# A change to a kernel

A Trainium2 kernel in raw Bass. Each change is traced through the code before it is run; then its result is given, and at the end why.

## The inputs

From the reference program:

~~~python
D_MODEL = 1024
BATCH = 1
SEQ = 256
DEPTH = 2
HEAD_DIM = 64
MLA_HEADS = 8
MLA_Q_RANK = 256
MLA_KV_RANK = 128
MLA_NOPE = 64
MLA_ROPE = 32
MLA_V = 64
DSA_HEADS = 4
IDX_HEADS = 8
IDX_DIM = 32
DSA_TOPK_MAX = 256
DIL_CONFIGS = ((128, 1), (512, 4), (2048, 16))
DIL_HEADS = 4
MIX_WIDTH = (MLA_HEADS + DSA_HEADS + DIL_HEADS) * HEAD_DIM
ROPE_THETA = 500000.0
ROT_HEAD_DIMS = HEAD_DIM // 4
ROT_IDX_DIMS = IDX_DIM // 4
Q_BLOCK = 128
N_GROUPS = 4
EXPERTS_PER_GROUP = 8
TOP_K_IN_GROUP = 2
EXPERT_HIDDEN = 256
DEEPNORM_ALPHA = (2.0 * DEPTH) ** 0.25
DEEPNORM_BETA = (8.0 * DEPTH) ** -0.25
LN_EPS = 1e-5
RMS_EPS = 1e-6
NEG_INF = -1e30
IN_SPLITS = (MLA_Q_RANK, MLA_KV_RANK, MLA_ROPE,
             DSA_HEADS * HEAD_DIM, HEAD_DIM, HEAD_DIM,
             IDX_HEADS * IDX_DIM, IDX_DIM, IDX_HEADS,
             3 * len(DIL_CONFIGS) * DIL_HEADS * HEAD_DIM)
IN_COLS = sum(IN_SPLITS)
GRID_W = 64
CTX_LEN = 256
N_MIXERS = 3
D_FF = 4 * D_MODEL
GLA_HEADS = 4
def setup_inputs(seed=0):
    out = dict(first_inputs(seed))
    for name, value in second_inputs(seed + 1).items():
        if name != "x":
            out[name + "_2"] = value
    return out
def setup_inputs(seed=0):
    import zlib
    import numpy as np
    out = dict(_drawn_inputs(seed))
    spreads = {}
    factors = {'mla_q_norm': 8.0,
     'mla_kv_norm': 8.0,
     'router_group_b': 8.0,
     'router_expert_b': 7.84,
     'gla_b_a2_2': 5.053,
     'gla_norm_2': 23.309,
     'ssd_conv_b_2': 8.0,
     'ssd_d_2': 8.0,
     'ssd_norm_2': 27.277}
    for name, (base, spread) in spreads.items():
        noise = np.random.default_rng([zlib.crc32(name.encode()), seed]).standard_normal(out[name].shape)
        drawn = base * np.exp(spread * noise) if base else spread * noise
        out[name] = __import__('jax').numpy.asarray(drawn.astype(out[name].dtype))
    for name, factor in factors.items():
        out[name] = (out[name] * factor).astype(out[name].dtype)
    return out
~~~

## The kernel

This version passes the check below. Parts that the changes do not touch are left out, as marked.

~~~python
import math
from contextlib import ExitStack
import numpy as np
import concourse.bass as bass
from concourse import mybir
F32 = mybir.dt.float32
F32R = mybir.dt.float32r
I32 = mybir.dt.int32
ALU = mybir.AluOpType
ACT = mybir.ActivationFunctionType
AX = mybir.AxisListType.X
P = 128
D = 1024
KT = D // P
SEQ = 256
TT = SEQ // P
DEPTH = 2
ALPHA = (2.0 * DEPTH) ** 0.25
LN_EPS, RMS_EPS = 1e-5, 1e-6
# ... lines 20 to 27 left out
CHUNK = 512
# ... lines 29 to 76 left out
def bc(ap, axis, n):
    v = ap.unsqueeze(axis)
    shape = list(v.shape)
    shape[axis] = n
    return v.broadcast_to(shape)
class Ring:
# ... lines 83 to 86 left out
    def plan(self, key, bank):
        self.at[key] = (bank, self.uses[bank])
        self.uses[bank] += 1
    def bank(self, key):
        return self.at[key][0]
    def claim(self, eng, key, l=0, step=0):
        b, i = self.at[key]
        eng.wait_ge(self.empty[b], l * self.uses[b] + (i + 1) + step)
    def filled(self, eng, key, l=0, step=0):
        b, i = self.at[key]
        eng.wait_ge(self.full[b], l * self.uses[b] + (i + 2) + step)
    def read(self, eng, key, l=0, step=0):
        b, i = self.at[key]
        eng.wait_ge(self.empty[b], l * self.uses[b] + (i + 2) + step)
    def fill_done(self, ins, key):
        ins.then_inc(self.full[self.at[key][0]], 1)
    def read_done(self, ins, key):
        ins.then_inc(self.empty[self.at[key][0]], 1)
def plan_block1(full, empty):
    r = Ring(full, empty)
    keys = []
# ... lines 108 to 156 left out
def block1(nc, io, c, XA, dram_ada):
    X = XA[:, 0:TT, :]
    with ExitStack() as ctx:
        place = [ctx]
        def sb(name, shape, dt=F32):
            return place[0].enter_context(nc.sbuf_tensor(name, shape, dt))
        def sem(name):
            return ctx.enter_context(nc.semaphore(name))
        ident, tab = c["ident"], c["tab"]
        bank = c["banks"]
# ... lines 167 to 171 left out
        MX = sb("MX", [P, 12, 4])
        SM = sb("SM", [P, 12, 4])
        ST = sb("ST", [P, 64])
# ... lines 175 to 250 left out
        sq_in, sq_out = sem("a_var"), sem("a_std")
# ... lines 252 to 302 left out
        def _(sp):
            for s in full + empty + used + [xs_free, xg_free, combined]:
                sp.sem_inc(s, 1)
            sp.sem_inc(start, 1)
            sp.dma_start(MASK[:], io["masks"]).then_inc(mask_in, 16)
            sp.dma_start(RC[:], io["route"]).then_inc(mask_in, 16)
            with sp.Fori(0, DEPTH, 1) as l:
                for n in range(NCH):
                    if n >= 2:
                        r.filled(sp, last_use[n - 2], l)
                    else:
                        sp.wait_ge((xs_free, xg_free)[n], l + 1)
                    for half in range(2):
                        src, dst = chunk_src(l, n, half)
                        sp.dma_start(dst, src).then_inc(w_in[n % 2], 16)
                sp.wait_ge(o_ready, l + 1)
                def load(q, k, ids, on):
                    sp.wait_ge(used[k], l * QUADS + (TURN_OF[q] + 1))
                    for part in range(1 if k == 2 and q >= MQ else 2):
                        if q < MQ:
                            g0, g1 = (2 * part, 2 * part + 2) if k == 2 else (0, 4)
                            src, dst = piece(k, part, l * NEXP + (4 * q + g0), g0, g1)
                            sp.dma_start(dst, src).then_inc(landed[k], 16)
                        else:
                            for g in range(4):
                                src, dst = piece(k, part, l * NEXP + ids[g], g, g + 1)
                                sp.dma_start(dst, src, cond=on[g]).then_inc(landed[k], 16)
                for k in range(3):
                    load(0, k, None, None)
                for a, o in STEPS_E:
                    ids = on = None
                    if o is not None:
                        if o == MQ:
                            sp.wait_ge(ids_rdy, l + 1)
# ... lines 337 to 350 left out
        def _(pool):
# ... lines 352 to 354 left out
            with pool.Fori(0, DEPTH, 1) as l:
# ... lines 356 to 362 left out
                pool.dma_start(GN[:, 0:QR].unsqueeze(1), io["mla_q_norm"][lay, :].partition_broadcast(P)).then_inc(consts_in, 16)
                pool.dma_start(GN[:, QR:QR + KVR].unsqueeze(1), io["mla_kv_norm"][lay, :].partition_broadcast(P)).then_inc(consts_in, 16)
# ... lines 365 to 369 left out
                pool.dma_start(RB[:, 0:GROUPS].unsqueeze(1), io["router_group_b"][lay, :].partition_broadcast(P)).then_inc(consts_in, 16)
                pool.dma_start(RB[:, GROUPS:].unsqueeze(1),
                               io["router_expert_b"].rearrange("l g e -> l (g e)")[lay, :].partition_broadcast(P)).then_inc(consts_in, 16)
                for n, name in enumerate(("ln1_g", "ln1_b")):
                    pool.dma_start(LN[:, n, :].unsqueeze(1), io[name][lay, :].partition_broadcast(P)).then_inc(ln_in, 16)
# ... lines 375 to 381 left out
                for s in range(2):
                    for a in range(2):
                        for b in range(2):
                            kind = 3 * a + b
                            pool.dma_start(c["acols"][:, lay, 2 * a + b, :, s],
                                           dram_ada.rearrange("l s (a k p) -> l s a p k", k=KT, p=P)[lay, s, kind].rearrange("o p k -> p o k"),
                                           allow_slow_non_contiguous=True).then_inc(acol_in, 16)
# ... lines 389 to 396 left out
                for n, name in enumerate(("ln2_g", "ln2_b")):
                    pool.dma_start(LN[:, n, :].unsqueeze(1), io[name][lay, :].partition_broadcast(P)).then_inc(ln_in, 16)
# ... lines 399 to 703 left out
        def _(act):
# ... lines 705 to 731 left out
            def deviation(l, nth, t):
                act.wait_ge(sq_in, 5 * l + 2 * nth + t + 1)
                c0 = t if nth else 1
                nc.scalar.activation(ST[:, 10 + c0:11 + c0], ST[:, 8 + c0:9 + c0], ACT.Sqrt).then_inc(sq_out, 1)
# ... lines 736 to 739 left out
            with act.Fori(0, DEPTH, 1) as l:
# ... lines 741 to 743 left out
                for n in range(N_IN):
# ... lines 745 to 748 left out
                    if n == 0:
                        act.wait_ge(sq_in, 5 * l + 2)
                        nc.scalar.activation(ST[:, 4:8], ST[:, 0:4], ACT.Sqrt).then_inc(sq_out, 1)
# ... lines 752 to 780 left out
                def weights_of(u):
                    n = (u % 2 + 1) * P
                    act.wait_ge(smax, l * 12 + (u + 1))
                    for h in range(4):
                        last = nc.scalar.activation(PR[:, u % 3, h, 0:n], PR[:, u % 3, h, 0:n], ACT.Exp,
                                                    bias=MX[:, u, h:h + 1], scale=1.0, accum_out=SM[:, u, h:h + 1])
# ... lines 787 to 809 left out
                def high_rows(l, t):
                    act.wait_ge(x_ready, 2 * TT * l + TT + t + 1)
                    nc.scalar.activation(XH[:, t], X[:, t, :].rearrange("p (n k) -> p k n", k=KT), ACT.Copy).then_inc(xh_done, 1)
# ... lines 813 to 835 left out
                def turned(q):
                    key = ("hT", q)
                    copy(l, key, H[q // MQ][:], bank[r.bank(key)][:, 0:2 * P].rearrange("p (f n) -> p f n", f=2))
# ... lines 839 to 861 left out
        def _(v):
# ... lines 863 to 888 left out
            def layer_norm(l, nth, t):
# ... lines 890 to 892 left out
                nc.vector.tensor_scalar(ST[:, 8 + t:9 + t], MV[:, t, 1:2], LN_EPS, None, ALU.add).then_inc(sq_in, 1)
# ... lines 894 to 896 left out
                v.wait_ge(sq_out, 5 * l + 2 * nth + t + 1)
# ... lines 898 to 994 left out
            nc.vector.memset(ST[:, 9:10], 1.0).then_inc(sq_in, 1)
            nc.vector.memset(ABIAS[:], 0.0).then_inc(abias_zero, 1)
            with v.Fori(0, DEPTH, 1) as l:
# ... lines 998 to 1004 left out
                nc.vector.tensor_scalar(ST[:, 0:4], ST[:, 0:4], RMS_EPS, None, ALU.add).then_inc(sq_in, 1)
                v.wait_ge(sq_out, 5 * l + 2)
# ... lines 1007 to 1061 left out
                for u in range(12):
# ... lines 1063 to 1080 left out
                    if u == 9:
# ... lines 1082 to 1085 left out
                        nc.vector.tensor_tensor(DW[:, 0], bc(DW[:, 2, :, 0, :], 2, 3),
                                                MX[:, 4:10, :].rearrange("p (g t) h -> p t g h", g=3), ALU.subtract).then_inc(dilm, 1)
# ... lines 1088 to 1143 left out
                nc.vector.tensor_tensor(RT[:, 1, :, 0:GROUPS], lg, bc(gmax, 2, GROUPS), ALU.subtract).then_inc(rexp_in, 1)
# ... lines 1145 to 1216 left out
def setup(nc, io, c, X):
    ident, snake, ramp, tab = c["ident"], c["snake"], c["ramp"], c["tab"]
    with ExitStack() as ctx:
        def sb(name, shape, dt=F32):
            return ctx.enter_context(nc.sbuf_tensor(name, shape, dt))
# ... lines 1222 to 1233 left out
        def _(sp):
            sp.dma_start(posi[:].unsqueeze(2), io["positions"].rearrange("b (t p) -> p t b", p=P), allow_slow_non_contiguous=True).then_inc(loaded, 16)
            sp.dma_start(freq[:], io["freqs"].partition_broadcast(P)).then_inc(loaded, 16)
            sp.dma_start(ramp[:], io["ramp"].partition_broadcast(P)).then_inc(loaded, 16)
            sp.dma_start(ident[:], io["ident"]).then_inc(loaded, 16)
            sp.dma_start(snake[:], io["snake"]).then_inc(loaded, 16)
            sp.dma_start(X[:], io["x"][0].rearrange("(t p) n -> p t n", p=P)).then_inc(loaded, 16)
            sp.dma_start(vecs[:, :, 0], io["c_2"][0].rearrange("(k p) -> p k", p=P), allow_slow_non_contiguous=True).then_inc(loaded, 16)
            sp.dma_start(vecs[:, :, 1], io["c_ctx_2"].rearrange("(k p) -> p k", p=P), allow_slow_non_contiguous=True).then_inc(loaded, 16)
            sp.wait_ge(loaded, 128)
# ... lines 1244 to 1277 left out
def constants(nc, ctx):
    def sb(name, shape):
        return ctx.enter_context(nc.sbuf_tensor(name, shape, F32))
# ... lines 1281 to 1284 left out
SLOTS = 2
NEGCLAMP = 43.0
GH, GK, GV, GR = 4, 128, 256, 16
# ... lines 1288 to 1296 left out
ADA = 6 * D
class Stage:
    def __init__(self, src, width, last):
        self.src, self.width, self.last = src, width, last
NB = 8
PIECES = 4
# ... lines 1303 to 1310 stand in the diff
        if b + 1 < NB:
            out += [("f1", b + 1, j) for j in range(4)]
        out += [("f2", b, n, kp) for n in range(2) for kp in range(2)]
    return out
def plan_block2(full, empty):
    r = Ring(full, empty)
    keys = []
    def turned(tag):
        return [("uT", tag, k) for k in range(KT)]
    def split(tag, nt):
        return [("uT", tag, s, j) for s in range(nt // 2) for j in range(4)]
    def plan_ffn(i):
        nt = 4 if i == 0 else 2
        sums = 0
        for kind, b, *rest in mlp_steps():
            if kind == "f1":
                r.plan(("f1", i, 4 * b + rest[0]), rest[0] % (2 if nt == 4 else 4))
            elif rest[1] == 1 and (nt == 4 or b == NB - 1):
                for t in range(nt):
                    r.plan(("f2", i, b, rest[0], t), 2 + sums % 6 if nt == 4 else 4 + sums)
                    sums += 1
    keys += split("m0", 4)
    keys += [("ga",)] + [("gl", h, z) for h in range(GH) for z in range(2)]
    keys += [("gq", h) for h in range(GH)] + [("gk", h) for h in range(GH)]
# ... lines 1335 to 1340 left out
    def head_out(h):
        return [("go", h, s) for s in range(2)]
    for n, k in enumerate(keys):
        r.plan(k, n % 8)
# ... lines 1345 to 1347 left out
    for (what, half), heads in zip((("gv", 0), ("gv", 1), ("gg", 0), ("gg", 1)), beside):
        for n, k in enumerate(along(what, half, range(4))):
            r.plan(k, 1 + n)
        for k in heads:
# ... lines 1352 to 1360 stand in the diff
        r.plan(("uT", "m1", s, j), b)
    keys = [("dt",), ("dtT",)]
    conv = []
# ... lines 1364 to 1370 left out
    keys += conv
    for n, k in enumerate(keys):
        r.plan(k, n % 8)
    def plan_group(g):
        r.plan(("cb", g), g % 2)
        r.plan(("ss", g), 2)
        r.plan(("sz", g), 3)
    plan_group(0)
    for g in range(SG_):
        r.plan(("yo", g), 4 + g % 2)
# ... lines 1381 to 1388 left out
    keys = [("sy", n, t) for n in range(2) for t in range(2)] + split("f1", 2)
# ... lines 1390 to 1396 left out
def plan_chunks(io):
# ... lines 1398 to 1403 left out
    def ffn(i):
        nt = 4 if i == 0 else 2
        for q, (kind, b, *rest) in enumerate(mlp_steps()):
            if q % 4 == 0:
                split = 64 * i + q + 4
# ... lines 1409 to 1441 left out
def block2(nc, io, c, XA, dram_cum, dram_ada):
    with ExitStack() as ctx:
        def sb(name, shape, dt=F32):
            return ctx.enter_context(nc.sbuf_tensor(name, shape, dt))
        def sem(name):
            return ctx.enter_context(nc.semaphore(name))
        ident, snake, bank = c["ident"], c["snake"], c["banks"]
        with ExitStack() as low:
            XLO = low.enter_context(nc.sbuf_tensor("XLO", [P, KT, 2 * SEQ], F32R))
            WLO = low.enter_context(nc.sbuf_tensor("WLO", [P, SLOTS, KT, CHUNK], F32R))
            XHG = low.enter_context(nc.sbuf_tensor("XHG", [P, KT, 2 * SEQ], F32R))
            WHL = low.enter_context(nc.sbuf_tensor("WHL", [P, 2, 1024], F32R))
        UT = sb("UT", [P, KT, 2 * SEQ])
        W = sb("W", [P, SLOTS, KT, CHUNK])
        MB = sb("MB", [P, 2, 2, D])
        LNP = sb("LNP", [P, 2, D])
        NEGM = sb("NEGM", [P, 2, P])
        YI = sb("YI", [P, 2, 256])
        NGC = sb("NGC", [P, 2 * KT])
        GCOL = sb("GCOL", [P, 3, 2, KT])
        FOLD = sb("FOLD", [P, KT, 2])
# ... lines 1463 to 1468 stand in the diff
        ARENA = 26624
        with ExitStack() as mlp:
            def ml(name, shape, dt=F32R):
                return mlp.enter_context(nc.sbuf_tensor(name, shape, dt))
# ... lines 1473 to 1480 left out
        with ExitStack() as conv:
            for name, n in (("ahead_of_XHI", 14336), ("XHI", 4096), ("ahead_of_PHI", 5120), ("PHI", 3072)):
                part = conv.enter_context(nc.sbuf_tensor(name, [P, n], F32R))
# ... lines 1484 to 1486 left out
        with ExitStack() as gla:
            for name, n in (("ahead_of_XHO", 16384), ("XHO", 4096)):
                part = gla.enter_context(nc.sbuf_tensor(name, [P, n], F32R))
            XHO = part[:].rearrange("p (k n) -> p k n", k=KT)
        A_ = sb("ARENA", [P, ARENA])
        cur = [0]
        def carve(n):
            a = cur[0]
            cur[0] += n
            assert cur[0] <= ARENA, cur[0]
            return A_[:, a:a + n]
        QD = carve(2048).rearrange("p (h n) -> p h n", h=GH)
        KD = carve(2048).rearrange("p (h n) -> p h n", h=GH)
        V = carve(4096).rearrange("p (t n) -> p t n", t=4)
        G = carve(4096).rearrange("p (t n) -> p t n", t=4)
        lg = carve(4096)
        LG = lg.rearrange("p (h z n) -> p h z n", h=GH, z=2)
        OT = lg.rearrange("p (h t n) -> p h t n", h=GH, t=4)
        HAT = carve(4096).rearrange("p (b z a n) -> p b z a n", b=2, z=2, a=2)
        KTOK = carve(2048).rearrange("p (b z c n) -> p b z c n", b=2, z=2, c=4)
        AM = carve(1024).rearrange("p (b n) -> p b n", b=2)
        S = carve(512).rearrange("p (z n) -> p z n", z=2)
# ... lines 1509 to 1515 stand in the diff
        def entering(h, s):
            if h % 2 == 0:
                return SRS[:, s]
# ... lines 1519 to 1521 left out
        BDL = carve(2048).rearrange("p (g n) -> p g n", g=SG_)
        CDL = carve(2048).rearrange("p (g n) -> p g n", g=SG_)
        XTOK = carve(8192).rearrange("p (t n) -> p t n", t=4)
        BTOK = carve(2048).rearrange("p (t g n) -> p t g n", t=2, g=SG_)
        SEGW = carve(4096).rearrange("p (b j h n) -> p b j h n", b=2, j=2, h=4)
        CBC = carve(4096).rearrange("p (b z h n) -> p b z h n", b=2, z=2, h=4)
        SEGD = carve(2048).rearrange("p (j z h n) -> p j z h n", j=2, z=2, h=4)
        SSB = carve(512)
        Z = carve(1024).rearrange("p (b t n) -> p b t n", b=2, t=2)
        CDS = A_[0:32, 21760:22272].rearrange("p (z n) -> p z n", z=2)
        DTL = A_[0:2 * SH, 21760:22272]
        XW = MB[:, :, 1, :].rearrange("p b (t n) -> p b t n", t=2)
# ... lines 1534 to 1537 left out
        CW = A_[:, o + 3088:o + 3280].rearrange("p (m k) -> p m k", k=6)
# ... lines 1539 to 1547 left out
        NCUM = sb("NCUM", [P, 2, 64])
# ... lines 1549 to 1555 left out
        landed = [sem(f"b_weights_landed{s}") for s in range(SLOTS)]
# ... lines 1557 to 1569 left out
        ssd_in = sem("b_ssd_small")
        ng_in = sem("b_norm_gain")
        gn_in = sem("b_gate_weights")
        gain_in = sem("b_gla_gain")
# ... lines 1574 to 1580 stand in the diff
        high_done = sem("b_x_high_part")
        dt_hi, dt_lo = sem("b_dt_weights_high"), sem("b_dt_weights_low")
        x_rdy = sem("b_x_ready")
        sq_in, sq_out = sem("b_var"), sem("b_std")
# ... lines 1585 to 1590 left out
        o_rdy = sem("b_gla_out")
# ... lines 1592 to 1605 left out
        go_hi = sem("b_gla_out_high_part")
# ... lines 1607 to 1666 left out
        def _(sp):
            for s in full + empty:
                sp.sem_inc(s, 1)
            sp.sem_inc(start, 1)
            for n, key in enumerate(order):
                if n >= SLOTS:
                    old = order[n - SLOTS]
                    if chunks[old].last is None:
                        sp.wait_ge(part_done, partial.index(old) + 1)
                    elif isinstance(chunks[old].last, int):
                        sp.wait_ge(lo_done, chunks[old].last)
                    else:
                        r.filled(sp, chunks[old].last)
                for half in range(2):
                    if key[0] == "f2":
                        dst = rows_view(n % SLOTS)[:, 2 * half:2 * half + 2, :]
                        src = chunks[key].src[:, 2 * half:2 * half + 2, :]
                    else:
# ... lines 1685 to 1690 stand in the diff
            pool.dma_start(GB2[:], io["gla_b_a2_2"][0].rearrange("z (h p) -> p (z h)", p=P), allow_slow_non_contiguous=True).then_inc(rows_in, 16)
            pool.dma_start(TRI, io["tri"]).then_inc(w2_in, 16)
            pool.dma_start(RST, io["restart"].partition_broadcast(P)).then_inc(w2_in, 16)
            pool.dma_start(NEGM[:], io["neg"]).then_inc(w2_in, 16)
            def ln_load(i, j):
                n = 2 * i + j
                if n:
# ... lines 1698 to 1709 stand in the diff
            pool.wait_ge(w2_zero, 1)
            for z in range(2):
# ... lines 1712 to 1726 stand in the diff
            ln_load(0, 0)
            ln_load(0, 1)
            r.filled(pool, ("f1", 0, 4 * NB - 1))
            for k in range(SCONV):
                pool.dma_start(CVR[k:k + 1, :], io["ssd_conv_w_2"][0, k:k + 1, :]).then_inc(conv_in, 16)
            pool.dma_start(CVR[5:6, :], io["ssd_conv_b_2"][0:1, :]).then_inc(conv_in, 16)
            pool.dma_start(DROW[:, 0, :], io["ssd_dt_bias_2"].rearrange("a z h -> a (z h)")[0, :].partition_broadcast(P)).then_inc(ssd_in, 16)
# ... lines 1734 to 1740 stand in the diff
            pool.dma_start(dram_cum.rearrange("z h n -> h z n"), CDS[:]).then_inc(cum_st, 16)
            pool.wait_ge(cum_st, 16)
            pool.wait_ge(xd_rdy, NX + 2 * SG_)
            r.filled(pool, ("xt", NX + SG_ - 1))
            for g in range(SG_):
# ... lines 1746 to 1748 left out
                for z in range(2):
                    pool.dma_start(CBC[:, g % 2, z], dram_cum[z, 4 * g:4 * g + 4, :].partition_broadcast(P)).then_inc(cbc_in[g % 2], 16)
            ln_load(1, 1)
        @block.tensor
        def _(pe):
            pe.wait_ge(start, 1)
            def weights(key):
                n = number[key]
                pe.wait_ge(landed[n % SLOTS], 32 * (n // SLOTS + 1))
                return W[:, n % SLOTS]
            def mm(key, cols, lhs, rhs, start=True, stop=True, rows=P):
                return nc.tensor.matmul(bank[r.bank(key)][0:rows, cols[0]:cols[1]], lhs, rhs, start=start, stop=stop)
            def turn(key, j, src):
# ... lines 1762 to 1769 stand in the diff
                        ready(k)
                    for t in range(nt):
                        if snaked and t < 2:
                            last = mm(key, (t * P, (t + 1) * P), src(t, k), snake[:])
                        else:
                            last = turn(key, t, src(t, k))
                    r.fill_done(last, key)
            def x_tile(t, k):
                return XA[:, t, k * P:(k + 1) * P]
            def turned_x(tag, nt, snaked, before):
                for s in range(nt // 2):
                    if before is not None:
                        pe.wait_ge(x_rdy, before + 2 * s + 2)
                    for j in range(4):
                        key = ("uT", tag, s, j)
                        r.claim(pe, key)
                        for k in (2 * j, 2 * j + 1):
                            for t in (2 * s, 2 * s + 1):
                                c = 2 * (k % 2) + t % 2
                                if snaked and t < 2:
# ... lines 1790 to 1793 left out
            def out_tile(t, k):
# ... lines 1795 to 1945 left out
            part("gg", 0, (0, 1))
            head_out(0)
            head_states(1)
            part("gg", 0, (2, 3))
            head_out(1)
            part("gg", 1, (0, 1))
            head_pre(2)
            part("gg", 1, (2,))
            head_pre(3)
            part("gg", 1, (3,))
            for t in range(4):
# ... lines 1957 to 1965 stand in the diff
            part("gy", 1, (3,), (0,))
            part("gy", 1, (3,), (1,))
            for t in (2, 3):
                part("gy", 1, range(4), (t,))
# ... lines 1970 to 1976 left out
            turned_x("m1", 4, True, X_LN[0])
            n = number[("dt",)] % SLOTS
# ... lines 1979 to 1981 left out
            for k in range(KT):
                if k % 2 == 0:
                    pe.wait_ge(x_low, 4 + k // 2 + 1)
                for z, (a, x) in enumerate(((PHI[:, 2], XHI), (PHI[:, 2], XLO), (WLO[:, n], XHI))):
# ... lines 1986 to 2120 left out
        def _(act):
# ... lines 2122 to 2125 left out
            def turned(tag, nt, lay, kind):
                for k in range(KT):
                    key = ("uT", tag, k)
                    b = bank[r.bank(key)]
                    r.filled(act, key)
                    if kind is None:
                        last = nc.scalar.activation(UT[:, k, 0:nt * P], b[:, 0:nt * P], ACT.Copy)
                    else:
                        for s in range(nt // 2):
                            last = nc.scalar.activation(UT[:, k, s * SEQ:(s + 1) * SEQ], b[:, s * SEQ:(s + 1) * SEQ], ACT.Identity,
                                                        bias=acols[:, lay, kind, k, s:s + 1], scale=acols[:, lay, kind + 1, k, s:s + 1])
                    r.read_done(last, key)
            def split(tag, s, lay, kind, high):
                for j in range(4):
                    key = ("uT", tag, s, j)
                    r.filled(act, key)
                    for k in (2 * j, 2 * j + 1):
                        last = nc.scalar.activation(high[:, k, s * SEQ:(s + 1) * SEQ], bank[r.bank(key)][:, (k % 2) * SEQ:(k % 2 + 1) * SEQ],
                                                    ACT.Identity, bias=acols[:, lay, kind, k, s:s + 1], scale=acols[:, lay, kind + 1, k, s:s + 1])
                    last.then_inc(high_done, 1)
            def high_parts(i, q0, q1):
                for q, (kind, b, *rest) in tuple(enumerate(STEPS_F))[q0:q1]:
                    if q % 4 == 0:
                        n = number[(kind, i, b)]
                        act.wait_ge(landed[n % SLOTS], 32 * (n // SLOTS + 1))
                    if q >= PIECES:
                        piece_used(act, i, q - PIECES)
                    nc.scalar.activation(piece_view(WPH, q), piece_src(i, q), ACT.Copy).then_inc(hi_done, 1)
            def std(n, a, b):
                act.wait_ge(sq_in, n)
                nc.scalar.activation(ST[:, 16 + a:16 + b], ST[:, a:b], ACT.Sqrt).then_inc(sq_out, 1)
            act.wait_ge(cols_rdy, 1)
            def high_piece(p):
                if p == 0 or gp_chunk(p) != gp_chunk(p - 1):
                    n = gp_chunk(p)
                    act.wait_ge(landed[n % SLOTS], 32 * (n // SLOTS + 1))
                if p >= 4:
                    gp_used(act, p - 4)
                nc.scalar.activation(gp_high(p), gp_raw(p), ACT.Copy).then_inc(g_hi, 1)
# ... lines 2165 to 2173 left out
            for h in range(GH):
                nc.scalar.activation(LSG[:, h, :], LSG[:, h, :], ACT.Ln, bias=1.0).then_inc(lsg_out, 1)
# ... lines 2176 to 2193 left out
            for h in range(GH):
                high_piece(4 + h)
                copy(("gq", h), QD[:, h, :], bank[r.bank(("gq", h))][:, :], scale=GK ** -0.5)
# ... lines 2197 to 2210 left out
            part("gv", 1, range(4))
            high_piece(20)
            key_turns(1)
            for p in (21, 22, 23):
# ... lines 2215 to 2233 stand in the diff
            act.wait_ge(folded, 1)
            for s in range(2):
                for t in (2 * s, 2 * s + 1):
                    std(SQ_LN[0] + t, t, t + 1)
                split("f0", s, 0, 2, UH)
            high_parts(0, PIECES, len(STEPS_F))
            copy(("cw",), CW, bank[r.bank(("cw",))][:, 0:192].rearrange("p (m k) -> p m k", k=6))
            std(SQ_LN[1], 0, 2)
            split("m1", 0, 1, 0, XHI)
            std(SQ_LN[1] + 1, 2, 4)
            n = number[("dt",)]
            act.wait_ge(landed[n % SLOTS], 32 * (n // SLOTS + 1))
            nc.scalar.activation(PHI[:, 2, :, 0:2 * SH], W[:, n % SLOTS, :, 0:2 * SH], ACT.Copy).then_inc(dt_hi, 1)
            split("m1", 1, 1, 0, XHI)
            def conv_high(m):
                n = number[("sc", m // 4)]
                if m % 4 == 0:
                    act.wait_ge(landed[n % SLOTS], 32 * (n // SLOTS + 1))
                if m >= 2:
                    r.filled(act, ("sc", m - 3) if m >= 3 else ("dt",))
                nc.scalar.activation(PHI[:, m % 3], W[:, n % SLOTS, :, (m % 4) * P:(m % 4 + 1) * P], ACT.Copy).then_inc(conv_hi, 1)
# ... lines 2255 to 2273 left out
            for m in range(NX + 2 * SG_ + 1):
# ... lines 2275 to 2282 left out
                if m >= 1:
# ... lines 2284 to 2288 left out
                    bias = CW[:, q, 5:6]
                    if q < NX:
                        nc.scalar.activation(XD[:, q % 2, :].rearrange("p (s n) -> p s n", s=2), acc, ACT.Silu, bias=bias).then_inc(xd_rdy, 1)
                    elif q < NX + SG_:
                        nc.scalar.activation(BDL[:, q - NX, :], acc[:, 0, :], ACT.Silu, bias=bias)
                        nc.scalar.activation(XD[:, q % 2, SEQ:2 * SEQ], acc[:, 1, :], ACT.Silu, bias=bias).then_inc(xd_rdy, 1)
                    else:
                        nc.scalar.activation(CDL[:, q - NX - SG_, :], acc[:, 0, :], ACT.Silu, bias=bias).then_inc(xd_rdy, 1)
# ... lines 2297 to 2310 left out
            def segments(g):
# ... lines 2312 to 2314 left out
                for jt in range(2):
                    it = 1 - jt
                    for h in range(4):
                        col = jt * SH + 4 * g + h
                        nc.scalar.activation(SEGW[:, g % 2, jt, h, it * P:(it + 1) * P], CBC[:, g % 2, jt, h, it * P:(it + 1) * P], ACT.Exp,
                                             bias=NCUM[:, jt, col:col + 1])
# ... lines 2321 to 2336 left out
            def turned_out(g):
# ... lines 2338 to 2340 left out
                for q in range(2):
                    k = 2 * g + q
                    last = nc.scalar.activation(XTOK[:, 2 + q, g * SEQ:(g + 1) * SEQ], b[:, q * SEQ:(q + 1) * SEQ], ACT.Copy,
                                                scale=NGC[:, k:k + 1])
# ... lines 2345 to 2366 left out
        def _(v):
# ... lines 2368 to 2371 left out
            def variances(t0, t1):
# ... lines 2373 to 2376 left out
                nc.vector.tensor_scalar(ST[:, t0:t1], MV[:, t0:t1, 1], LN_EPS, None, ALU.add).then_inc(sq_in, 1)
            def normalize(nsq, t0, t1):
                variances(t0, t1)
                v.wait_ge(sq_out, nsq)
                nc.vector.reciprocal(ST[:, 32 + t0:32 + t1], ST[:, 16 + t0:16 + t1])
                v.drain()
                for t in range(t0, t1):
                    nc.vector.tensor_scalar(XA[:, t, :], XA[:, t, :], MV[:, t, 0:1], ST[:, 32 + t:33 + t],
                                            ALU.subtract, ALU.mult).then_inc(x_rdy, 1)
# ... lines 2386 to 2390 left out
            def lows(tag, s, lay, kind, high, low, done, first):
                sl = slice(s * SEQ, (s + 1) * SEQ)
                for j in range(4):
                    key = ("uT", tag, s, j)
                    v.wait_ge(high_done, first + 4 * s + j + 1)
                    for k in (2 * j, 2 * j + 1):
                        nc.vector.tensor_scalar(UT[:, k, sl], bank[r.bank(key)][:, (k % 2) * SEQ:(k % 2 + 1) * SEQ],
                                                acols[:, lay, kind + 1, k, s:s + 1], acols[:, lay, kind, k, s:s + 1], ALU.mult, ALU.add)
                    v.drain().then_inc(r.empty[r.bank(key)], 1)
# ... lines 2400 to 2406 stand in the diff
                        key = (name, *args, n, t)
                        tmp = TMPR[:, (n * nt + t) % 2, :]
                        r.filled(v, key)
                        if scale is None:
                            last = nc.vector.tensor_tensor(tmp, bank[r.bank(key)][:, :], MB[:, a, t // 2, sl], ALU.mult)
                        else:
                            last = nc.vector.scalar_tensor_tensor(tmp, bank[r.bank(key)][:, :], scale(t), MB[:, a, t // 2, sl], ALU.mult, ALU.mult)
                        r.read_done(last, key)
# ... lines 2415 to 2421 left out
            def last_norm(nth, nsq, nt):
                variances(0, nt)
                v.wait_ge(ln_in, 32 * nth)
                for t in range(nt):
                    nc.vector.scalar_tensor_tensor(XA[:, t, :], XA[:, t, :], MV[:, t, 0:1], LNP[:, 0, :], ALU.subtract, ALU.mult)
                v.wait_ge(sq_out, nsq)
# ... lines 2428 to 2431 left out
            def low_part(i, q):
                v.wait_ge(hi_done, 64 * i + q + 1)
                nc.vector.tensor_tensor(piece_view(WPL, q), piece_src(i, q), piece_view(WPH, q).bitcast(F32),
                                        ALU.subtract).then_inc(lo_done, 1)
            def ffn(i, nt):
# ... lines 2437 to 2451 left out
                def sums(b, n):
# ... lines 2453 to 2455 left out
                    for t in range(nt):
                        key = ("f2", i, b, n, t)
                        r.filled(v, key)
                        r.read_done(nc.vector.tensor_tensor(TMPF[:, t % 2, :], bank[r.bank(key)][:, :], MB[:, 1, t // 2, sl], ALU.mult), key)
# ... lines 2460 to 2462 left out
                        if b == NB - 1:
                            stats(t, n)
                            if n == 1 and t % 2 == 1 and i == 0:
                                normalize(SQ_LN[1] + t // 2, t - 1, t + 1)
                for q, (kind, b, *rest) in enumerate(STEPS_F):
# ... lines 2468 to 2471 left out
                        if q == 1 + nt:
                            last.then_inc(gained, 1)
                    if kind == "f1":
# ... lines 2475 to 2480 stand in the diff
            for s in range(2):
                lows("m0", s, 0, 0, XHG, XLO, g_xlow, 0)
            v.wait_ge(w2_in, 48)
            v.wait_ge(rows_in, 16)
            def gate_logits(h):
                for z in range(2):
                    key = ("gl", h, z)
                    r.filled(v, key)
                    r.read_done(nc.vector.tensor_scalar(LG[:, h, z, :], bank[r.bank(key)][:, :], GB2[:, z * GH + h:z * GH + h + 1],
                                                        None, ALU.add), key)
            def gate_logs(h):
                v.wait_ge(lsg_out, h + 1)
                L = LG[:, h].rearrange("p z n -> p (z n)")
                return nc.vector.scalar_tensor_tensor(L, L, 0.0, LSG[:, h, :], ALU.min, ALU.subtract)
# ... lines 2495 to 2551 left out
            def states(h):
                for n in range(3):
# ... lines 2554 to 2566 left out
                    r.read_done(last, key)
# ... lines 2568 to 2574 left out
            def head_taken(h):
                for s in range(2):
                    key = ("go", h, s)
                    r.filled(v, key)
                    r.read_done(nc.vector.tensor_copy(OT[:, h, 2 * s:2 * s + 2, :],
                                                      bank[r.bank(key)][:, :].rearrange("p (j n) -> p j n", j=2)), key)
            def squares(h):
                for t in range(4):
                    if t % 2 == 0:
# ... lines 2584 to 2607 stand in the diff
            head_hats(1)
            attn_mask(0)
            states(0)
            attn_mask(1)
            head_taken(0)
            states(1)
            head_cums(2)
            squares(0)
            head_hats(2)
# ... lines 2617 to 2642 stand in the diff
                nc.vector.tensor_tensor(FOLD[:], scale, bc(GCOL[:, n, 1, :], 2, 2), ALU.mult)
                v.drain()
                nc.vector.tensor_tensor(shift, shift, FOLD[:], ALU.add)
                nc.vector.tensor_tensor(scale, scale, bc(GCOL[:, n, 0, :], 2, 2), ALU.mult)
                v.drain()
            v.drain().then_inc(folded, 1)
            def gy_between(n, t):
# ... lines 2650 to 2652 left out
                if n == 1 and t % 2 == 1:
                    lows("f0", t // 2, 0, 2, UH, UL, ul_done, 8)
            residual("gy", (), 4, 0, SQ_LN[0], None, gy_between)
            ffn(0, 4)
            lows("m1", 0, 1, 0, XHI, XLO, x_low, 16)
            n = number[("dt",)] % SLOTS
            v.wait_ge(dt_hi, 1)
            nc.vector.tensor_tensor(WLO[:, n, :, 0:2 * SH], W[:, n, :, 0:2 * SH], PHI[:, 2, :, 0:2 * SH].bitcast(F32),
                                    ALU.subtract).then_inc(dt_lo, 1)
# ... lines 2662 to 2665 left out
            def conv_low(m):
                w = (slice(None), number[("sc", m // 4)] % SLOTS, slice(None), slice((m % 4) * P, (m % 4 + 1) * P))
                v.wait_ge(conv_hi, m + 1)
                nc.vector.tensor_tensor(WLO[w], W[w], PHI[:, m % 3].bitcast(F32), ALU.subtract).then_inc(conv_lo, 1)
# ... lines 2670 to 2786 left out
            nc.vector.tensor_tensor(UT[:, :, 0:SEQ], XLO[:, :, 0:SEQ].bitcast(F32), XHI[:, :, 0:SEQ].bitcast(F32), ALU.add).then_inc(x_whole, 1)
# ... lines 2788 to 2802 left out
            v.drain().then_inc(sq_in, 1)
            v.wait_ge(sq_out, SQ_RMS)
# ... lines 2805 to 2822 left out
def hybrid_kernel(nc, io, out):
    with ExitStack() as ctx:
# ... lines 2825 to 2827 left out
        dram_ada = nc.dram_tensor("ada_rows", [DEPTH, 2, ADA], F32, kind="Internal").ap()
# ... lines 2829 to 2837 left out
        def _(sp):
            sp.dma_start(out[0].rearrange("(t p) n -> p t n", p=P), X).then_inc(stored, 16)
            sp.wait_ge(stored, 16)
# ... lines 2841 to 2846 left out
    arrays, io = {}, {}
# ... lines 2848 to 2850 left out
        io[name] = nc.dram_tensor(f"in_{name}", a.shape, _mybir.dt.from_np(a.dtype), kind="ExternalInput").ap()
# ... lines 2852 to 2855 left out
~~~

## The check

Each version is built for the chip and then run in the instruction-level simulator with its race detector on. The run must end, and the outputs must be finite and agree with the reference within bounds. A version can fail by a data race, a semaphore race, a deadlock, NaN or inf, wrong values, a read of memory that it has not written, or a refusal by the build. The simulator fills memory that was never written with NaN and refuses most reads of bytes that still belong to an earlier tile. The race detector takes semaphore waits and drains, with what follows from them, as order. Queue order serves between TensorE's matmuls and transposes, except in the row-tile case below; on another engine it does not order a compute instruction's write after an earlier compute instruction's read, whatever the distance. It also counts as data races, when nothing orders them, two engines on one PSUM bank and 32-partition quadrant, reads included; two matmuls from different row tiles of one tiling mode into one bank and quadrant; and two Pool instructions in which different Q7 cores both read or both write the same 16 partitions, the cores being counted from each operand's start partition. A wait on an engine's compute instruction covers its earlier compute instructions. Most reads of SBUF or PSUM bytes last written under another tensor's name are refused, padding included.

## Change 1, to the kernel above

~~~diff
--- before.py
+++ after.py
@@ -1303,8 +1303,8 @@
 CUM_AT = 8
 TINY = 1e-37
 X_LN = (4, 8, 10, 12)
-SQ_LN = (3, 7, 10, 12)
-SQ_RMS = 9
+SQ_LN = (2, 6, 9, 11)
+SQ_RMS = 8
 def mlp_steps():
     out = [("f1", 0, j) for j in range(4)]
     for b in range(NB):
@@ -1352,9 +1352,11 @@
             r.plan(k, (5, 6, 7, 0)[turn % 4])
             turn += 1
     keys = []
-    keys += turned("o0") + [("gy", n, t) for n in range(2) for t in range(4)] + split("f0", 4)
+    keys += turned("o0") + [("gy", n, t) for n in range(2) for t in range(4)]
     for n, k in enumerate(keys):
-        r.plan(k, n % 8)
+        r.plan(k, (1 + n) % 8)
+    for k, b in zip(split("f0", 4), (1, 2, 3, 4, 0, 5, 6, 7)):
+        r.plan(k, b)
     plan_ffn(0)
     r.plan(("cw",), 0)
     for (s, j), b in zip(((s, j) for s in range(2) for j in range(4)), (0, 1, 6, 7, 2, 3, 4, 5)):
@@ -1463,6 +1465,7 @@
         RMS = sb("RMS", [P, 2, SG_])
         acols = c["acols"]
         GB2 = sb("GB2", [P, 8])
+        REPS = sb("RMS_EPS_COLUMN", [P, 1])
         ST = sb("ST2", [P, 96])
         BN = sb("BN2", [P, 4, 2, 6])
         MV = sb("MV2", [P, 4, 2])
@@ -1509,7 +1512,7 @@
         TRI = carve(256).rearrange("p (z n) -> p z n", z=2)
         RST = carve(512)
         SRS = carve(1536).rearrange("p (s z n) -> p s z n", s=3, z=2)
-        GGAIN = carve(256)
+        GGAIN = carve(256)[:, 0:2]
         AT = A_[0:2 * GR, 20480:20992]
         WA2 = A_[0:2 * GR, 20992:22016].rearrange("p (z n) -> p z n", z=2)
         LSG = V.rearrange("p t n -> p (t n)").rearrange("p (h n) -> p h n", h=GH)
@@ -1574,7 +1577,8 @@
         cum_st = sem("b_cum_stored")
         cbc_in = [sem(f"b_cum_spread{s}") for s in range(2)]
         sums_in = sem("b_sum_matrices")
-        mb_in = sem("b_ada_gains")
+        mb_in, mb2_in = sem("b_ada_gains"), sem("b_ada_gains_second_layer")
+        hd_out = sem("b_head_std")
         cols_rdy = sem("b_ada_cols")
         gcol_in, folded = sem("b_ln_columns"), sem("b_ada_cols_folded")
         gained = sem("b_ln_gain_applied")
@@ -1685,6 +1689,10 @@
                         dst = W[:, n % SLOTS, 4 * half:4 * half + 4, 0:chunks[key].width]
                         src = chunks[key].src[:, 4 * half:4 * half + 4, :]
                     sp.dma_start(dst, src).then_inc(landed[n % SLOTS], 16)
+                if key == ("gg", 0):
+                    for a in range(2):
+                        for s in range(2):
+                            sp.dma_start(MB[:, a, s, :], dram_ada[0, s, (2 + 3 * a) * D:(3 + 3 * a) * D].partition_broadcast(P)).then_inc(mb_in, 16)
         @block.gpsimd
         def _(pool):
             pool.wait_ge(start, 1)
@@ -1698,12 +1706,10 @@
                     pool.wait_ge(gained, n)
                 pool.dma_start(LNP[:, 0, :], io["ln_g_2"][i, j, :].partition_broadcast(P)).then_inc(ln_in, 16)
                 pool.dma_start(LNP[:, 1, :], io["ln_b_2"][i, j, :].partition_broadcast(P)).then_inc(ln_in, 16)
-            def gains_load(i):
-                if i:
-                    pool.wait_ge(x_rdy, X_LN[1])
+            def gains_load():
+                pool.wait_ge(x_rdy, X_LN[1])
                 for a in range(2):
-                    for s in range(2 if i == 0 else 1):
-                        pool.dma_start(MB[:, a, s, :], dram_ada[i, s, (2 + 3 * a) * D:(3 + 3 * a) * D].partition_broadcast(P)).then_inc(mb_in, 16)
+                    pool.dma_start(MB[:, a, 0, :], dram_ada[1, 0, (2 + 3 * a) * D:(3 + 3 * a) * D].partition_broadcast(P)).then_inc(mb2_in, 16)
             def low_piece(p):
                 pool.wait_ge(g_hi, p + 1)
                 nc.gpsimd.tensor_tensor(gp_low(p), gp_raw(p), gp_high(p).bitcast(F32), ALU.subtract).then_inc(g_lo, 1)
@@ -1712,15 +1718,13 @@
                 pool.dma_start(WA2[z * GR:(z + 1) * GR, z, :], io["gla_w_a2_2"][0, z]).then_inc(gn_in, 16)
             for p in range(4):
                 low_piece(p)
-            pool.dma_start(GGAIN, io["gla_norm_2"][0, :].partition_broadcast(P)).then_inc(gain_in, 16)
+            pool.dma_start(GGAIN, io["gla_norm_2"][0].rearrange("(k p) -> p k", p=P), allow_slow_non_contiguous=True).then_inc(gain_in, 16)
             for n in range(3):
                 for q, name in enumerate(("ln_g_2", "ln_b_2")):
                     pool.dma_start(GCOL[:, n, q, :], io[name][n // 2, n % 2].rearrange("(k p) -> p k", p=P),
                                    allow_slow_non_contiguous=True).then_inc(gcol_in, 16)
             for p in range(4, YP):
                 low_piece(p)
-            r.filled(pool, ("gg", 1, 3))
-            gains_load(0)
             for p in range(YP, len(GP)):
                 low_piece(p)
             r.filled(pool, ("gy", 1, 3))
@@ -1734,7 +1738,7 @@
             pool.dma_start(DROW[:, 1, :], io["ssd_a_log_2"].rearrange("a z h -> a (z h)")[0, :].partition_broadcast(P)).then_inc(ssd_in, 16)
             pool.dma_start(DROW[:, 2, 0:SH], io["ssd_d_2"][0, :].partition_broadcast(P)).then_inc(ssd_in, 16)
             pool.dma_start(NGC[:], io["ssd_norm_2"][0].rearrange("(k p) -> p k", p=P), allow_slow_non_contiguous=True).then_inc(ng_in, 16)
-            gains_load(1)
+            gains_load()
             pool.dma_start(SUMS, io["sums"]).then_inc(sums_in, 16)
             ln_load(1, 0)
             r.read(pool, ("cd",))
@@ -1762,8 +1766,8 @@
                 m = src.shape[1]
                 k = src.shape[0]
                 return nc.tensor.transpose(bank[r.bank(key)][0:m, j * P:j * P + k], src, ident[0:k, 0:k])
-            def turned(tag, src, nt, snaked, ready=None):
-                for k in range(KT):
+            def turned(tag, src, nt, snaked, ready=None, ks=range(KT)):
+                for k in ks:
                     key = ("uT", tag, k)
                     r.claim(pe, key)
                     if ready is not None:
@@ -1957,9 +1961,10 @@
                 r.read(pe, ("gv", 1, t))
             head_states(2)
             head_states(3)
+            turned("o0", out_tile, 4, True, lambda k: pe.wait_ge(o_rdy, 1), range(0, 4))
             head_out(2)
             head_out(3)
-            turned("o0", out_tile, 4, True, lambda k: pe.wait_ge(o_rdy, 1 if k < KT // 2 else 2))
+            turned("o0", out_tile, 4, True, lambda k: pe.wait_ge(o_rdy, k // 2), range(4, KT))
             await_turned("o0")
             part("gy", 0, range(4))
             part("gy", 1, (0, 1, 2), (0, 1))
@@ -2215,19 +2220,35 @@
                 high_piece(p)
             part("gg", 0, range(4))
             high_piece(24)
+            def out_high(k):
+                key = ("uT", "o0", k)
+                r.filled(act, key)
+                nc.scalar.activation(XHO[:, k, :], bank[r.bank(key)][:, :], ACT.Copy, scale=GGAIN[:, k % 2:k % 2 + 1]).then_inc(go_hi, 1)
+            def head_std(h):
+                for s in range(2):
+                    key = ("go", h, s)
+                    r.filled(act, key)
+                    for j in range(2):
+                        t = 2 * s + j
+                        nc.scalar.activation(OT[:, h, t, :], bank[r.bank(key)][:, j * GV:(j + 1) * GV], ACT.Square, scale=GV ** -0.5,
+                                             accum_out=ST[:, 4 * h + t:4 * h + t + 1])
+                act.drain()
+                nc.scalar.activation(ST[:, 16 + 4 * h:20 + 4 * h], ST[:, 4 * h:4 * h + 4], ACT.Sqrt, bias=REPS[:, 0:1]).then_inc(hd_out, 1)
             decays(2)
             decays(3)
+            std(1, 0, 8)
             key_turns(2)
             key_turns(3)
-            std(1, 0, 8)
             part("gg", 1, range(4))
+            act.wait_ge(gain_in, 16)
+            for k in range(0, 4):
+                out_high(k)
+            head_std(2)
             for p in range(YP, YP + 4):
                 high_piece(p)
-            std(2, 8, 16)
-            for k in range(KT):
-                key = ("uT", "o0", k)
-                r.filled(act, key)
-                nc.scalar.activation(XHO[:, k, :], bank[r.bank(key)][:, :], ACT.Copy).then_inc(go_hi, 1)
+            head_std(3)
+            for k in range(4, KT):
+                out_high(k)
             for p in range(YP + 4, len(GP)):
                 high_piece(p)
             high_parts(0, 0, PIECES)
@@ -2400,7 +2421,7 @@
                     nc.vector.tensor_tensor(low[:, 2 * j:2 * j + 2, sl], UT[:, 2 * j:2 * j + 2, sl], high[:, 2 * j:2 * j + 2, sl].bitcast(F32),
                                             ALU.subtract).then_inc(done, 1)
             def residual(name, args, nt, a, nsq, scale=None, between=None):
-                v.wait_ge(mb_in, 64 if name == "gy" else 96)
+                v.wait_ge(*((mb_in, 64) if name == "gy" else (mb2_in, 32)))
                 for n in range(2):
                     sl = slice(n * CHUNK, (n + 1) * CHUNK)
                     for t in range(nt):
@@ -2475,6 +2496,7 @@
                         hidden(b, rest[0])
                     elif rest[1] == 1:
                         sums(b, rest[0])
+            nc.vector.memset(REPS[:], RMS_EPS)
             nc.vector.memset(WA2, 0.0).then_inc(w2_zero, 1)
             nc.vector.tensor_scalar(acols[:, :, 1::2], acols[:, :, 1::2], 1.0, None, ALU.add).then_inc(cols_rdy, 1)
             v.drain()
@@ -2584,24 +2606,41 @@
                         v.drain()
                     nc.vector.tensor_tensor_reduce(KD[:, 1, (t % 2) * GV:(t % 2 + 1) * GV], OT[:, h, t, :], OT[:, h, t, :], 1.0 / GV, 0.0,
                                                    ALU.mult, ALU.add, ST[:, 4 * h + t:4 * h + t + 1])
-            def gains(n):
+            def variance():
+                v.drain()
+                nc.vector.tensor_scalar(ST[:, 0:8], ST[:, 0:8], RMS_EPS, None, ALU.add).then_inc(sq_in, 1)
+            def normed():
+                v.wait_ge(sq_out, 1)
+                nc.vector.reciprocal(ST[:, 16:24], ST[:, 16:24])
+                v.drain()
                 for t in range(4):
-                    r.read(v, ("gg", n, t))
-                for t in range(4):
-                    g = G[:, t, n * CHUNK:(n + 1) * CHUNK].rearrange("p (h n) -> p h n", h=2)
-                    nc.vector.tensor_tensor(g, g, bc(GGAIN, 1, 2), ALU.mult)
-            def variance(n):
-                v.drain()
-                nc.vector.tensor_scalar(ST[:, 8 * n:8 * n + 8], ST[:, 8 * n:8 * n + 8], RMS_EPS, None, ALU.add).then_inc(sq_in, 1)
-            def normed(n):
-                v.wait_ge(sq_out, n + 1)
-                nc.vector.reciprocal(ST[:, 16 + 8 * n:24 + 8 * n], ST[:, 16 + 8 * n:24 + 8 * n])
-                v.drain()
-                for h in (2 * n, 2 * n + 1):
+                    r.read(v, ("gg", 0, t))
+                for h in range(2):
                     for t in range(4):
                         nc.vector.scalar_tensor_tensor(OT[:, h, t, :], OT[:, h, t, :], ST[:, 16 + 4 * h + t:17 + 4 * h + t],
                                                        G[:, t, h * GV:(h + 1) * GV], ALU.mult, ALU.mult)
                 v.drain().then_inc(o_rdy, 1)
+            def normed_taken(h):
+                v.wait_ge(hd_out, h - 1)
+                nc.vector.reciprocal(ST[:, 16 + 4 * h:20 + 4 * h], ST[:, 16 + 4 * h:20 + 4 * h])
+                v.drain()
+                for t in range(4):
+                    r.read(v, ("gg", 1, t))
+                for s in range(2):
+                    key = ("go", h, s)
+                    r.filled(v, key)
+                    for j in range(2):
+                        t = 2 * s + j
+                        last = nc.vector.scalar_tensor_tensor(OT[:, h, t, :], bank[r.bank(key)][:, j * GV:(j + 1) * GV],
+                                                              ST[:, 16 + 4 * h + t:17 + 4 * h + t], G[:, t, h * GV:(h + 1) * GV],
+                                                              ALU.mult, ALU.mult)
+                    r.read_done(last, key)
+                v.drain().then_inc(o_rdy, 1)
+            def out_low(k):
+                key = ("uT", "o0", k)
+                v.wait_ge(go_hi, k + 1)
+                r.read_done(nc.vector.scalar_tensor_tensor(XLO[:, k, :], bank[r.bank(key)][:, :], GGAIN[:, k % 2:k % 2 + 1],
+                                                           XHO[:, k, :].bitcast(F32), ALU.mult, ALU.subtract), key)
             head_cums(0)
             head_cums(1)
             head_hats(0)
@@ -2617,26 +2656,20 @@
             head_taken(1)
             head_cums(3)
             squares(1)
-            variance(0)
+            variance()
             head_hats(3)
             attn_mask(2)
             attn_mask(3)
+            normed()
             states(2)
             states(3)
             v.wait_ge(gain_in, 16)
-            gains(0)
-            normed(0)
-            head_taken(2)
-            gains(1)
-            head_taken(3)
-            squares(2)
-            squares(3)
-            variance(1)
-            normed(1)
-            for k in range(KT):
-                key = ("uT", "o0", k)
-                v.wait_ge(go_hi, k + 1)
-                r.read_done(nc.vector.tensor_tensor(XLO[:, k, :], bank[r.bank(key)][:, :], XHO[:, k, :].bitcast(F32), ALU.subtract), key)
+            for k in range(0, 4):
+                out_low(k)
+            normed_taken(2)
+            normed_taken(3)
+            for k in range(4, KT):
+                out_low(k)
             v.wait_ge(gcol_in, 96)
             for lay, kind, n in ((0, 2, 0), (1, 0, 1), (1, 2, 2)):
                 shift, scale = acols[:, lay, kind], acols[:, lay, kind + 1]
~~~

### Trace

1. The diff, hunk by hunk.
   - `SQ_LN`, `SQ_RMS`: each drops by 1.
   - Bank plan: `o0`/`gy` take bank `(1+n)%8`, and `f0` takes (1,2,3,4,0,5,6,7).
   - New SBUF tensor `REPS` [P,1].
   - `GGAIN` becomes the first two columns of its carve of 256.
   - New semaphores `mb2_in`, `hd_out`.
   - SP issues four DMAs into `MB` after chunk `("gg", 0)`, counting on `mb_in`.
   - Pool: `gains_load` now serves the second layer only. `GGAIN` is loaded as columns. The `r.filled(pool, ("gg", 1, 3))` wait and `gains_load(0)` are removed.
   - PE: `turned` takes `ks`. The `o0` turns 0..3 move ahead of `head_out(2)` and `head_out(3)`.
   - ACT: `out_high` and `head_std` are new, and `std(2, 8, 16)` goes.
   - `residual` waits on the new pair.
   - DVE: `memset(REPS)`, one-argument-free `variance` and `normed`, `normed_taken`, `out_low`; `gains` is removed.

2. `sq_in` counts. The GLA part raised `sq_in` twice and now raises it once, by `variance()`. The gy norms then take 2, 3, 4, 5 from `std(SQ_LN[0] + t, ...)`, the next norms take 6 and 7, the RMS takes 8, and the following norms start at 9 and 11. The tuple (2, 6, 9, 11) with 8 matches. `std(1, 0, 8)` waits for 1, and `normed` waits `sq_out` for 1. The counts close.

3. `hd_out`. `head_std(2)` raises it to 1 and `head_std(3)` to 2. `normed_taken(h)` waits `h - 1`, which is 1 and then 2. Each `head_std` puts `act.drain()` between the accumulator writes and the Sqrt. The Sqrt writes `ST[:, 24:28]` or `ST[:, 28:32]`, and DVE reads them after its wait. The columns `ST[:, 8:16]` have no other printed writer here. This closes.

4. Bank plan. `o0` key k is key n = k, so bank `(1+k)%8`: k = 0..3 take banks 1 to 4, and k = 4..7 take 5, 6, 7, 0. The gy keys n = 8..15 take the same cycle 1..7, 0. Each has a claim through `r.claim`. The `f0` keys use every bank once. The (5, 6, 7, 0) rotation holds the head products, so `o0` 0..3 avoid those banks while `go` for heads 2 and 3 is open. In-order uses per bank can be followed only partly, because some plan lines are left out. No conflict shows.

5. `GGAIN`. The DMA view `(k p) -> p k` of 256 values gives [128, 2], which matches the new slice. The column k%2 is the feature half of a 256-wide head, and transposed tile k holds features of head k//2, so the per-partition scale is the right one. ACT waits `gain_in` 16 and DVE waits 16. `REPS` is set by DVE before `w2_zero`, long before ACT reads it through semaphores that DVE raises later. Both close.

6. `o_rdy`. `normed()` raises 1 for heads 0 and 1, then `normed_taken` raises 2 and 3. PE turns k = 0..3 wait for 1, k = 4, 5 wait for `k // 2` = 2, and k = 6, 7 wait for 3. PE issues `head_out(2)` after turns 0..3, and those depend only on `normed()`, which precedes `states(2)` on DVE. No cycle shows in the printed order.

7. The `MB` load. Which bytes are `MB`? `low` opens `XLO` (8*512 = 4096 words), `WLO` (2*8*512 = 8192), `XHG` (4096) and `WHL` (2048), and closes before `UT` (4096), `W` (8192), `MB` (2*2*1024 = 4096) and `LNP` (2048) are opened. The offsets are the same: `XLO` on `UT` at 0, `WLO` on `W` at 4096, `XHG` on `MB` at 12288, `WHL` on `LNP` at 16384. The in-place subtraction in `lows` and the final sum of `XLO` into `UT` agree with this layout. So a load of `MB` overwrites `XHG`, the high part of the GLA input, written through `lows("m0", s, 0, 0, XHG, XLO, g_xlow, 0)` and its partner `split`.

8. Until when is `XHG` needed? The planned parts are `("gv", 0), ("gv", 1), ("gg", 0), ("gg", 1)`. ACT makes high weight pieces up to 24 around `part("gg", 0, ...)` and `part("gg", 1, ...)`, and Pool makes the low ones before `YP`. The gg products are therefore split products on the high and low inputs, and the high input is `XHG`. The matmul lines themselves are left out. The removed Pool wait `r.filled(pool, ("gg", 1, 3))` stood exactly ahead of the old `MB` load and covered the last such product.

9. Does anything on SP replace that wait? At the turn of `("gg", 0)`, SP waits only for the user of `order[n - 2]`, with `SLOTS` = 2, which is an earlier chunk. It then issues the two halves of `("gg", 0)` and at once the four `MB` DMAs. The matmuls of `("gg", 0)` cannot start before that chunk lands, and `("gg", 1)` comes later still. No semaphore on SP stands for either. PE does not wait for `mb_in` either. The write of 4096 words per partition under `MB` is thus unordered with PE's reads of `XHG` for `("gg", 0)`.

10. `XHO`, briefly. `XHO` starts 16384 words into the arena, after `QD` 2048, `KD` 4096, `V` 8192, `G` 12288 and `lg` 16384, so it covers `HAT`. `out_high(0..3)` writes words 16384 to 18431, which is `HAT` b = 0. Head 2 would use that half if b is h % 2. PE now issues `head_out(2)` after those turns, and ACT does not wait for it. Whether `head_out` reads `HAT` is in left-out lines, so this stays a second, likely place.

11. Weighing. The counts, the gain columns and the new `ST` flow hold. The early `MB` load over `XHG` has no order against the `("gg", 0)` matmuls on any schedule, and the race detector should report it. The same overlap could instead show as a read of bytes last written under `MB`, or as wrong gates, but the unordered write comes first. The forecast is a data race.

Verdict before the run: it fails with a data race (chance of passing: 7 in 100).

### Result

The version failed with a data race.

~~~text
RaceCondition: Single-core race (core 0)
WRITE(MB) without proper synchronization with prior op READ(XHG) which is PE instruction #3938, but this WRITE is only synchronized with PE instructions through #3920. The current op is SDMA packets on HWDGE queue of SP (qSPDynamicHW) engines 0,1,2,3,4,5,6,7,8,9,10,11,12,13,14,15 (#211 on engine 0).
Prior Instruction I-6888 :  PE Matmult out=[dt.float32@bank1_set:[[512, 128], [1, 512]]] in=[dt.float32r@WLO_set:[[8192, 128], [1, 512]], dt.float32r@XHG_set:[[4096, 128], [1, 128]]] start_tensor_calc=False stop_tensor_calc=False tile_size=(128, 128) tile_position=(0, 0) 
Current Instruction I-6154 :  SP DMACopy out=[dt.float32@MB_set:[[4096, 128], [1, 1024]]] in=[dt.float32@ada_rows_set+2048:[[0, 128], [1, 1024]]] queue=qSPDynamicHW mode=Copy oob_is_err=True cce_op=AluOpType.bypass single_packet=False ant_dge_precooked=True  update:S[b_ada_gains]+=16
~~~

## Trying a fix

Step 9 found it: the SP write of MB (#211, raising b_ada_gains) is ordered only through PE #3920, before the XHG read at #3938. A wait on ("gg", 1, 3) is missing. Step 10's XHO write likely makes the same slip over HAT; head_std(2) goes first.

~~~diff
--- before.py
+++ after.py
@@ -1690,5 +1690,6 @@
                         src = chunks[key].src[:, 4 * half:4 * half + 4, :]
                     sp.dma_start(dst, src).then_inc(landed[n % SLOTS], 16)
-                if key == ("gg", 0):
+                if n >= SLOTS and order[n - SLOTS] == ("gg", 1):
+                    r.filled(sp, ("gg", 1, 3))
                     for a in range(2):
                         for s in range(2):
@@ -2242,7 +2243,7 @@
             part("gg", 1, range(4))
             act.wait_ge(gain_in, 16)
+            head_std(2)
             for k in range(0, 4):
                 out_high(k)
-            head_std(2)
             for p in range(YP, YP + 4):
                 high_piece(p)
~~~

SP now waits for the last gate product before writing MB, two chunks after ("gg", 1), so that product's weights are already loaded. head_std(2) waits for both head-2 outputs before XHO is written. The mb_in, hd_out and go_hi totals stay. The risks are a chunk key or head dependency in left-out lines, or another hidden fault; the printed order shows no cycle, so a pass is more likely. Chance of passing: 77 in 100.

The patched version passed the check.

The run confirms that the `MB` load is now ordered after the gate product; no chip was run. The move to a point behind SP's wait for `("gg", 1, 3)` cures the fault and keeps the load on SP, giving up its overlap with the products of both `gg` chunks. Putting `head_std(2)` ahead of `out_high(0..3)` rests on a guess that `head_out(2)` reads `HAT`. It was not tried alone, so its need is unproven, and it gives up an overlap.

## Why change 1 failed

The rule comes from the check's text: accesses to the same bytes by different engines, or by an engine and a DMA, need order that follows from semaphore waits or drains when at least one of them is a write. The message shows that this holds whatever the tensor's name. Before the change, Pool's `r.filled(pool, ("gg", 1, 3))` gave that order.

A chip could be harmed too. No wait on SP in the failing version holds the DMA back until PE's last read of `XHG`, and the Trainium skill's overview calls unsynced concurrent access to the same memory a real hazard. An early landing would corrupt the `XHG` values that the remaining products read (not run).

The trace in hindsight. Steps 7 to 9 decided it, and the runs bear them out. One detail of step 7 is false: `lows` does not write `XHG`, since it writes `UT` and `low` and only reads `high`; the writer is `split` on ACT. The forecast does not rest on that detail. Step 6 is also wrong that turns 0..3 depend only on `normed()`: `turned` calls `r.claim(pe, key)` as well, so each also waits until its bank, one of 1 to 4, has been read out. The forecast does not rest on this either.

Step 8 rested on left-out matmul lines; the message confirms that `XHG` feeds a product with `WLO`, though not that the part is gg. Step 4 was partly unseen.

Step 10's second place, `XHO` over `HAT`, was not reported, and whether `head_out` reads `HAT` stays unseen. The patched version orders the first four `out_high` writes after head 2's outputs through `head_std(2)`; the other four follow `o0` turns that PE issues after `head_out(3)`.

To carry over. When a load into a buffer that overlays an earlier scoped tensor moves to another queue, list the waits that stood before it and check that the load is still ordered after every earlier use of those bytes under the old name, by a wait on the new queue or by what follows from its waits.
